# A change to a kernel

A Trainium2 kernel in raw Bass. Each change is traced through the code before it is run; then its result is given, and at the end why.

## The inputs

From the reference program:

~~~python
D_MODEL = 1024
BATCH = 1
SEQ = 256
DEPTH = 2
N_MIXERS = 2
N_RWKV_LAYERS = (DEPTH + 1) // 2
N_ATTN_LAYERS = DEPTH // 2
RMS_EPS = 1e-6
N_MOD = 6
RWKV_HEAD = 64
RWKV_HEADS = D_MODEL // RWKV_HEAD
D_DECAY_LORA = 64
D_AAA_LORA = 64
D_GATE_LORA = 128
RWKV_GN_EPS = 64e-5
N_DIRS = 2
N_SHIFT_MIX = 6
ATTN_GROUPS = ((128, 1), (512, 4), (2048, 16))
N_GROUPS = len(ATTN_GROUPS)
ATTN_HEADS = 8
ATTN_HEAD_DIM = D_MODEL // ATTN_HEADS
QKV_WIDTH = N_GROUPS * 3 * ATTN_HEADS * ATTN_HEAD_DIM
Q_BLOCK = 64
NEG_INF = -1e30
N_EXPERT_GROUPS = 4
EXPERTS_PER_GROUP = 8
TOP_K_INNER = 2
D_EXPERT = D_MODEL // 4
PLE_DIM = 256
HEAD_DIM = 64
DIFF_HEADS = 4
DSA_HEADS = 8
IDX_HEADS = 8
IDX_DIM = 64
TOPK_MAX = 256
N_GROUPS_2 = 4
TOP_K_IN_GROUP = 2
D_EXPERT_2 = 256
ROPE_THETA = 500000.0
ROT_DIM = HEAD_DIM // 4
Q_BLOCK_2 = 128
LN_EPS = 1e-5
NEG_INF_2 = -1e30
ALPHA = (2 * DEPTH) ** 0.25
BETA = (8 * DEPTH) ** -0.25
DIFF_WIDTH = DIFF_HEADS * 2 * HEAD_DIM
def setup_inputs(seed=0):
    out = dict(first_inputs(seed))
    for name, value in second_inputs(seed + 1).items():
        if name != "x":
            out[name + "_2"] = value
    return out
def setup_inputs(seed=0):
    import zlib
    import numpy as np
    out = dict(_drawn_inputs(seed))
    spreads = {}
    factors = {'norm_tm_g': 3.221,
     'rw_ln_w': 4.915,
     'rw_ln_b': 5.738,
     'moe_router_g_b': 4.126,
     'moe_router_e_b': 4.551,
     'diff_subln_g_2': 8.0,
     'ln1_g_2': 3.022,
     'ln1_b_2': 2.935,
     'b_route_group_2': 8.0,
     'b_route_expert_2': 6.328,
     'ln2_g_2': 3.303,
     'ln2_b_2': 3.112}
    for name, (base, spread) in spreads.items():
        noise = np.random.default_rng([zlib.crc32(name.encode()), seed]).standard_normal(out[name].shape)
        drawn = base * np.exp(spread * noise) if base else spread * noise
        out[name] = __import__('jax').numpy.asarray(drawn.astype(out[name].dtype))
    for name, factor in factors.items():
        out[name] = (out[name] * factor).astype(out[name].dtype)
    return out
~~~

## The kernel

This version passes the check below. Parts that the changes do not touch are left out, as marked.

~~~python
import math
from contextlib import ExitStack
import numpy as np
import concourse.bass as bass
from concourse import mybir
F32 = mybir.dt.float32
I32 = mybir.dt.int32
ALU = mybir.AluOpType
ACT = mybir.ActivationFunctionType
X = mybir.AxisListType.X
MUL, ADD, SUB, MAX = ALU.mult, ALU.add, ALU.subtract, ALU.max
P = 128
T, D = 256, 1024
TILES = T // P
K8 = D // P
DEPTH = 2
SLOTS, SLOT = 12, 2048
BESIDE = range(16, 22)
KEPT = (BESIDE[0] - SLOTS) * SLOT
# ... lines 20 to 24 left out
HALF = 512
# ... lines 26 to 31 left out
EXPERTS = N_GROUPS * PER_GROUP
F = 256
ROUNDS, WIDE = 11, 4
CAP = P // WIDE
EX = (WIDE - 1) * ROUNDS
# ... lines 37 to 40 left out
W_IN_HALVES = [SEG["dq"], SEG["dk"], SEG["dv"], SEG["sq"], SEG["sk"], SEG["sv"]] + [SEG["ga"] + j * HALF for j in range(4)]
# ... lines 42 to 45 left out
ALPHA = (2 * DEPTH) ** 0.25
# ... lines 47 to 49 left out
        self.sem, self.base = sem, 0
# ... lines 51 to 54 left out
class Chain:
    def __init__(self, sem):
        self.sem, self.n = sem, 0
    def mark(self, ins):
        self.n += 1
        ins.then_inc(self.sem, 1)
    def link(self, eng, ins):
        self.mark(ins)
# ... lines 63 to 66 left out
    def take(self, n):
        assert self.at + n <= self.width, (self.at + n, self.width)
        v = self.buf[:, self.at:self.at + n]
        self.at += n
        return v
class Core:
    pass
def plan_streams(a):
# ... lines 75 to 80 left out
    def moe(layer, i, gate, up, down):
# ... lines 82 to 85 left out
        def first(q, ws=range(WIDE - 1)):
            for e, w in ((w * ROUNDS + q, w) for w in ws):
                if e < EXPERTS:
                    for half, v in enumerate((g, u)):
                        units.append(v[e])
                        tags.append((f"{'gu'[half]}{layer}", e))
                        places.append(("first", (WIDE - 1) * q + w, half))
        def second(q, ws=range(WIDE - 1)):
            for e, w in ((w * ROUNDS + q, w) for w in ws):
                if e < EXPERTS:
                    units.append(d[e])
                    tags.append((f"d{layer}", e))
                    places.append(("second", (WIDE - 1) * q + w, 0))
        first(0)
        first(1, (1, 2))
        second(1, (1, 2))
# ... lines 102 to 109 stand in the diff
    def conditions(i, spans):
        return jobs(a["ada_w"][i], [(j * D, D) for j in spans])
    def woven(name, main, i, places, each):
        side = conditions(i, LATER)
        units, tags = [], []
        for m, u in enumerate(main):
            units.append(u)
            tags.append((name, m))
            for _ in range(each if m in places else 0):
# ... lines 119 to 123 left out
    for i in range(DEPTH):
# ... lines 125 to 139 left out
    for i in range(DEPTH):
        plan.append(("taken", SCRATCH))
        plan.append((f"win{i}", jobs(a["w_in_2"][i], [(SEG["iq"], SEG["ga"] - SEG["iq"])]) +
                     jobs(a["w_in_2"][i], [(c0, HALF) for c0 in W_IN_HALVES], per=4)))
# ... lines 144 to 149 left out
        units = moe(DEPTH + i, i, a["w_exp_gate_2"], a["w_exp_up_2"], a["w_exp_down_2"])
        plan += [(f"moe{DEPTH + i}", *(v[:6] for v in units)), ("hold", 0), (f"moe{DEPTH + i}", *(v[6:] for v in units))]
    return plan
def make_core(nc, ctx, a):
# ... lines 154 to 162 left out
    k.gate_row = sb("gate_rows", [P, 2, D])
# ... lines 164 to 169 left out
    k.ada_cols = sb("condition_columns", [P, DEPTH, 8, K8])
    k.desc = sb("descending", [P, PER_GROUP])
    k.places = sb("places", [P, PLACES])
    k.stat = sb("statistics", [P, 64])
    k.cos = sb("cos", [P, TILES, ROT // 2])
    k.sin = sb("sin", [P, TILES, ROT // 2])
    k.ps = ctx.enter_context(nc.psum_tensor("ps", [P, 8, HALF], F32))
    def sem(name):
        return ctx.enter_context(nc.semaphore(name))
    k.landed = [sem(f"slot_landed{s}") for s in range(BESIDE.stop)]
    k.used, k.used_second = sem("units_used"), sem("second_layers_used")
# ... lines 181 to 184 left out
        Signal(sem(n)) for n in ("small_landed", "early_landed", "router_landed", "stored"))
# ... lines 186 to 189 left out
        Signal(sem(n)) for n in ("ada_read", "ada_made", "ada_moved", "ada_rows", "lora_landed", "norm_ready", "ada_landed"))
# ... lines 191 to 193 left out
        Signal(sem(name)) for name in (
            "columns_moved", "rotated", "turned_in", "features_moved", "index_made", "index_moved", "units_scored",
            "units_scaled", "units_exp", "units_mixed", "units_turned", "units_moved", "units_valued", "units_out",
            "branch_ready"))
# ... lines 198 to 202 left out
    (k.slots_built, k.gated_built, k.taken, k.taken_act, k.taken_vec, k.turned, k.hidden_moved, k.gated_moved, k.silu_ready,
     k.hidden_ready, k.out_half, k.out_moved0, k.out_moved1) = (
        Signal(sem(name)) for name in (
            "slots_built", "gated_built", "tokens_taken", "taken_by_scalar", "taken_by_vector", "turned", "hidden_moved",
            "gated_moved", "silu_ready", "hidden_ready", "out_half", "out_moved0", "out_moved1"))
    (k.route_logits, k.route_turned, k.route_ranks, k.route_steps, k.route_exp, k.route_rows, k.route_constants,
     k.embed_turned, k.embed_ready, k.gates_ready) = (
        Signal(sem(name)) for name in (
            "route_logits", "route_turned", "route_ranks", "route_steps", "route_exponents", "route_rows", "route_constants",
            "embed_turned", "embed_ready", "gates_ready"))
    k.over_landed = [sem(f"overflow_landed{i}") for i in range(2 * DEPTH)]
    k.over_turn = [sem(f"overflow_turn{i}") for i in range(2 * DEPTH)]
# ... lines 215 to 222 left out
        Signal(sem(name)) for name in ("squares_ready", "bonus_ready", "variance_ready", "roots_ready",
                                       "output_ready"))
    k.plan, k.starts, k.stops, n = [], {}, [], 0
    k.slots, k.last, k.rounds, ring = [], [-1] * BESIDE.stop, [0] * BESIDE.stop, range(SLOTS)
    k.at, k.freed, k.turn = {}, [], {}
    for name, units, *tags in plan_streams(a):
# ... lines 229 to 242 left out
        def take(at, sem_, count):
            k.slots.append((at, k.last[at], k.rounds[at]))
            k.last[at] = len(k.slots) - 1
            k.rounds[at] += 1
            k.freed.append((sem_, count))
        if len(tags) == 2:
            layer = int(name[3:])
            if layer not in k.turn:
                age = lambda at: k.last[at]
                k.turn[layer] = (sorted(range(0, 8, 2), key=age) + [*BESIDE[0:4:2]],
                                 sorted(range(8, SLOTS), key=age) + [*BESIDE[4:]])
            for kind, m, half in tags[1]:
                if kind == "first":
                    take(k.turn[layer][0][m % 6] + half, k.used, start + 2 * m + half + 1)
                else:
                    take(k.turn[layer][1][m % 6], k.used_second, EXPERTS * layer + m + 1)
# ... lines 259 to 278 left out
def ahead(k, sp, end, most=None):
# ... lines 280 to 283 left out
    if most is not None:
# ... lines 285 to 299 left out
def project_tokens(k, pe, units, xT, rows, width, set_, per=2, ready=None, tile_done=None, tiles=(0, 1), release=None):
    halves = [(0, min(HALF, width))] + ([(HALF, width - HALF)] if width > HALF else [])
    for u in range(rows // per):
        landed(k, pe, units[u])
        if ready is not None:
            ready(u)
        w = unit(k, units[u], width, per)
        def product(kk, tile):
            s = per * u + kk
            for h, (c0, n) in enumerate(halves):
                mm = pe.matmul(k.ps[:, set_ * 4 + tile * 2 + h, 0:n], xT[:, s, tile * P:(tile + 1) * P],
                               w[:, kk, c0:c0 + n], start=(s == 0), stop=(s == rows - 1))
                if release is not None and (kk, tile, h) == (0, 0, 0) and release(u):
                    mm.then_inc(k.used, release(u))
            return mm
        if tile_done is None or u + 1 < rows // per:
# ... lines 316 to 325 left out
def project_features(k, pe, units, xT, rows, set_, ready=None, release=None):
    for u in range(rows // 2):
        landed(k, pe, units[u])
        if ready is not None:
            ready(u)
        w = unit(k, units[u], D)
        for kk in range(2):
            s = 2 * u + kk
            for m in range(K8):
# ... lines 335 to 337 left out
                if release is not None and (kk, m) == (0, 0) and release(u):
# ... lines 339 to 353 left out
        mm = pe.matmul(k.ps[:, bank_, m * K8 + s:m * K8 + s + 1], acc[:, s:D:K8], ones, start=True, stop=True)
    mm.then_inc(k.ada_made.sem, 1)
def condition_rows(k, pe, acc, bank_):
    ones = k.desc[:, PER_GROUP - 1:PER_GROUP].to_broadcast([P, P])
    for h in range(2):
        mm = pe.matmul(k.ps[:, bank_ + h, :], ones, acc[:, h * HALF:(h + 1) * HALF], start=True, stop=True)
    mm.then_inc(k.ada_made.sem, 1)
def condition_halves(k, pe, acc, bank_):
    ones = k.desc[:, PER_GROUP - 1:PER_GROUP].to_broadcast([P, 32])
    for h in range(2):
        mm = pe.matmul(k.ps[32 * h:32 * h + 32, bank_, :], ones, acc[:, h * HALF:(h + 1) * HALF], start=True, stop=True,
# ... lines 365 to 369 left out
def condition_out(k, link, vec, i, norm, bank_, m, spans):
    for n, j in enumerate(spans):
        src = k.mod[:, j, :] if bank_ is None else k.ps[:, bank_, (m + n) * K8:(m + n + 1) * K8]
# ... lines 373 to 376 left out
def load_gate_bias(k, eng, i, rows, landed_):
    for g in range(2):
        for h in range(2):
            c0, r = (3 * g + 2) * D + h * HALF, 32 * (2 * g + h)
            eng.dma_start(rows[r:r + 1, :], k.a["ada_b"][i:i + 1, c0:c0 + HALF]).then_inc(landed_.sem, 16)
def add_gate_bias(vec, link, acc, rows, g):
    for h in range(2):
        r, c = 32 * (2 * g + h), slice(h * HALF, (h + 1) * HALF)
# ... lines 385 to 408 left out
def opening_phase(k, b):
# ... lines 410 to 428 left out
    for i in range(DEPTH):
# ... lines 430 to 434 left out
    with k.nc.Block() as block:
# ... lines 436 to 442 left out
        def _(pool):
            link = lambda ins: k.pool_chain.link(pool, ins)
# ... lines 445 to 461 left out
        def _(pe):
# ... lines 463 to 469 left out
            for m in range(4, 8):
                landed(k, pe, n0 + m)
                w = unit(k, n0 + m, D)
                for kk in range(2):
                    s = 2 * (m - 4) + kk
                    for h in range(2):
                        r = 32 * (2 * kk + h)
                        mm = pe.matmul(k.ps[r:r + 32, 5, :], k.cond[:, s:s + 1].to_broadcast([P, 32]),
                                       w[:, kk, h * HALF:(h + 1) * HALF], start=(m == 4), stop=(m == 7),
# ... lines 479 to 483 left out
            for s in range(K8):
                for h in range(2):
                    mm = pe.matmul(k.ps[h * CH:(h + 1) * CH, 4, K8 + s:K8 + s + 1], accs[1][:, s:HALF:K8], pick[:, h:h + 1],
# ... lines 487 to 489 left out
        def _(vec):
            link = lambda ins: k.vec_chain.link(vec, ins)
# ... lines 492 to 527 left out
            link(vec.tensor_copy(accs[1][:, 0:HALF], k.ps[:, 5, :]))
# ... lines 529 to 544 left out
        def _(act):
            link = lambda ins: k.act_chain.link(act, ins)
# ... lines 547 to 589 left out
def to_features_phase(k, src, dst, rows, end, norm=None, loaded=0, first=None):
# ... lines 591 to 594 left out
    with k.nc.Block() as block:
# ... lines 596 to 613 left out
        def _(pe):
# ... lines 615 to 621 left out
            transposes(k, pe, src if norm is None else xn, rows, 0).then_inc(k.pe_done.sem, 1)
# ... lines 623 to 658 left out
def residual_phase(k, name, xT, which, first=()):
# ... lines 660 to 695 left out
def v3(ap, a, n):
    return ap.rearrange("p (a n) -> p a n", a=a)
STAGES = tuple(2 ** s for s in range(1, int(math.log2(CH)) + 1))
FS = 256
# ... lines 700 to 752 left out
def rwkv_project_phase(k, b):
# ... lines 754 to 759 left out
    with k.nc.Block() as block:
# ... lines 761 to 768 left out
        def _(act):
# ... lines 770 to 772 left out
            for j, dst in enumerate((b.rT, b.kT, b.v)):
# ... lines 774 to 777 left out
                act.activation(dst, bank(k, 4 * (j % 2), 4).rearrange("p (t d) -> p t d", t=dst.shape[1]),
                               ACT.Copy).then_inc(k.act_done.sem, 1)
            act.wait_ge(k.ada_made.sem, k.ada_made.at(4))
            act.activation(k.gate_row[:, :, :], v3(bank(k, 4, 4), 2, D), ACT.Copy).then_inc(k.ada_moved.sem, 1)
# ... lines 782 to 784 left out
            act.activation(b.ta, k.ps[:, 1, 0:T], ACT.Copy).then_inc(k.act_done.sem, 1)
# ... lines 786 to 913 left out
def rwkv_jobs():
    place, made, moved, settled, turn = {}, [0, 0], [0, 0], {}, 0
# ... lines 916 to 934 left out
def rwkv_mix_phase(k, b):
# ... lines 936 to 956 left out
    extra = c.take(2 * TILES * FS)
# ... lines 958 to 998 left out
    with k.nc.Block() as block:
# ... lines 1000 to 1241 left out
        def _(act):
# ... lines 1243 to 1248 left out
            def move_bonus(n):
                job_made(act, "bonus", 0, n)
                act.activation(bonus[:, n % 3], job_bank("bonus", 0, n)[:, 0:16], ACT.Copy).then_inc(move_done("bonus", 0, n), 1)
# ... lines 1252 to 1258 left out
            def move_tokens(kind, z, n):
                job_made(act, kind, z, n)
                dst = {"at": aw[:, z, :, 0], "bt": lq[:, z, :, 2], "kt": ktok[:, z]}[kind]
                act.activation(dst.rearrange("p (q o) n -> p q o n", q=2),
                               job_bank(kind, z, n).rearrange("p (o q n) -> p q o n", q=2, n=CH),
                               ACT.Copy).then_inc(move_done(kind, z, n), 1)
            def move_inverse(z, n, i):
                products(act, z, n, at_inv(i))
                act.activation(inv[:, z].rearrange("p o n -> p (o n)"), k.ps[:, 4 * z + 1, :],
                               ACT.Copy).then_inc(k.inverse_ready[z].sem, 1)
# ... lines 1269 to 1271 left out
            def move_inverse_t(n, i):
                products(act, 1, n, at_invt(i))
                act.activation(invT[:, 1].rearrange("p o n -> p (o n)"), k.ps[:, 4, :],
                               ACT.Copy).then_inc(k.inverse_t_ready[1].sem, 1)
# ... lines 1276 to 1280 left out
            for n in range(NB):
# ... lines 1282 to 1318 left out
                for z in range(2):
                    products(act, z, n, MV)
                    act.activation(aw[:, z, :, 1], v3(k.ps[:, 4 * z + 2, :], 8, CH), ACT.Copy).then_inc(k.values_ready[z].sem, 1)
                for z in range(2):
                    products(act, z, n, W)
                    act.activation(wg[:, z, 4:8].rearrange("p o w n -> p (o w n)"), k.ps[:, 4 * z + 1, :],
                                   ACT.Copy).then_inc(k.solved_ready[z].sem, 1)
                for z in range(2):
# ... lines 1327 to 1330 left out
                    for par in range(2):
                        act.activation(y[:, z, par], k.ps[:, 4 * z + par, 0:256].rearrange("p (m t n) -> p m t n", m=2, t=TILES),
                                       ACT.Copy).then_inc(k.output_copied[z].sem, 1)
            finish_roots(NB - 1)
        @block.vector
        def _(vec):
# ... lines 1337 to 1386 left out
            def finish_squares(n):
                link(vec.tensor_tensor(extra, ysb, ysb, MUL))
            def finish_variances(n):
                link(vec.tensor_reduce(var, per_head(extra), X, ADD))
# ... lines 1391 to 1402 left out
            def finish_extra(n):
                job_moved(vec, "bonus", 0, n)
                for z in range(2):
                    mark(vec.tensor_tensor(extra.rearrange("p (z t h n) -> p z t h n", z=2, t=TILES, n=HN)[:, z],
# ... lines 1407 to 1410 left out
            def finish_sum(n):
                link(vec.tensor_tensor(ysb, ysb, extra, ADD))
            def finish_gates(n):
                for z in range(2):
                    job_made(vec, "gate", z, n)
                    vec.tensor_tensor(ysb[:, z * HALF:(z + 1) * HALF], ysb[:, z * HALF:(z + 1) * HALF], job_bank("gate", z, n),
# ... lines 1417 to 1448 left out
            def move_factors(n, z):
                products(vec, z, n, G)
                both = k.ps[:, 4 * z:4 * z + 2, :].rearrange("p c (o w n) -> p c o w n", w=2, n=CH)
                one = id2.rearrange("p (c o n) -> p c o n", c=1, o=1).to_broadcast([P, 2, 4, CH])
                vec.tensor_tensor(phi[:, z], both[:, :, :, 1], one, ADD).then_inc(k.factors_ready[z].sem, 1)
                right = arts[:, n % 2, z, 1].rearrange("p (o c n) -> p c o n", c=2, n=CH)
                vec.tensor_tensor(out_of[:, z], both[:, :, :, 0], right, ADD).then_inc(k.factors_ready[z].sem, 1)
# ... lines 1456 to 1545 left out
def router_loads(k, i):
# ... lines 1547 to 1550 left out
    if i < DEPTH:
# ... lines 1552 to 1557 left out
    else:
        j = i - DEPTH
# ... lines 1560 to 1564 left out
def load_router(k, eng, i):
    if i < 2 * DEPTH:
        for dst, src in router_loads(k, i):
            eng.dma_start(dst, src).then_inc(k.router_landed.sem, 16)
def route_parts(k, i, logits_at, ranks_at):
    a = k.a
    first = i < DEPTH
    NR = N_GROUPS + EXPERTS
    c = Carver(k.region, k.region_w)
    k.key, k.gate = (c.take(ROUNDS * TILES * WIDE).rearrange("p (q t w) -> p q t w", q=ROUNDS, t=TILES) for _ in range(2))
    k.over = v3(c.take(TILES * EXPERTS), EXPERTS, TILES)
    k.count = c.take(1).bitcast(I32)
    k.spare = v3(c.take(2 * ROUNDS), 2, ROUNDS).bitcast(I32)
    k.xm = c.take(TILES * D).rearrange("p (t s m) -> p t s m", t=TILES, s=K8)
    k.moe_end = c.at
    before, ones, weigh = (c.take(P) for _ in range(3))
# ... lines 1581 to 1584 left out
    largest, spare = c.take(ROUNDS), v3(c.take(2 * ROUNDS), 2, ROUNDS)
# ... lines 1586 to 1591 left out
    m0, mm, pg, m1, m2, ex, w1, w2 = (cols[:, j, :] for j in range(8))
# ... lines 1593 to 1614 left out
    def ranks(pe):
        pe.wait_ge(k.route_steps.sem, k.route_steps.at(3))
        pe.wait_ge(k.route_constants.sem, k.route_constants.at(1))
        if first:
# ... lines 1619 to 1624 left out
    def start_sums(pe):
        pe.wait_ge(k.route_steps.sem, k.route_steps.at(4))
        for b in range(4):
            pe.matmul(k.ps[:, b, :], k.ident[:, :] if first else weigh, k.x[:, b // 2, (b % 2) * HALF:(b % 2 + 1) * HALF],
                      start=True, stop=True)
    def copy_rows(act):
        for tile in range(TILES):
            k.act_chain.mark(act.activation(k.xm[:, tile], k.x[:, tile].rearrange("p (m s) -> p s m", s=K8), ACT.Copy))
        act.wait_ge(k.act_chain.sem, k.act_chain.n)
    def move_rows(act):
        act.wait_ge(k.route_turned.sem, k.route_turned.at(1))
        act.activation(k.xm.rearrange("p t s m -> p (t s m)"), bank(k, 4, 4), ACT.Copy).then_inc(k.route_rows.sem, 1)
# ... lines 1637 to 1641 left out
    def constants(pool):
        link = lambda ins: k.pool_chain.link(pool, ins)
        link(pool.memset(ones, 1.0))
        if not first:
# ... lines 1646 to 1653 left out
        link(pool.iota(order_.bitcast(I32), pattern=[[1, WIDE - 1], [0, ROUNDS]], base=0, channel_multiplier=0))
        for z in range(2):
            for w in range(WIDE - 1):
                for odd in range(2):
                    link(pool.memset(slots_of[:, z, w * ROUNDS + odd:(w + 1) * ROUNDS:2], float(k.turn[i][z][3 * odd + w])))
        pool.sem_inc(k.route_constants.sem, 1)
    def choose(vec):
        link = lambda ins: k.vec_chain.link(vec, ins)
# ... lines 1662 to 1681 left out
        link(vec.scalar_tensor_tensor(out=e2, in0=oh1, scalar=-BIG, in1=sel, op0=MUL, op1=ADD))
# ... lines 1683 to 1711 left out
        link(vec.scalar_tensor_tensor(out=above, in0=totals, scalar=float(WIDE), in1=order_, op0=MUL, op1=ADD))
        link(vec.tensor_reduce(largest, by_round(above), X, MAX))
        link(vec.tensor_tensor(by_round(pick), by_round(above),
                               largest.rearrange("p (q a) -> p q a", a=1).to_broadcast([P, ROUNDS, WIDE - 1]), ALU.is_equal))
        link(vec.tensor_tensor(theirs, slots_of, each(pick), MUL))
        link(vec.tensor_reduce(spare, theirs.rearrange("p z (w q) -> p z q w", w=WIDE - 1), X, ADD))
        link(vec.tensor_copy(k.spare, spare))
# ... lines 1719 to 1722 left out
        link(vec.scalar_tensor_tensor(out=other, in0=other, scalar=float(CAP), in1=each(pick), op0=SUB, op1=MUL))
        link(vec.tensor_reduce(k.key[:, :, :, 0], by_round(other), X, ADD))
        link(vec.tensor_scalar(limit, pick, float(CAP), float(CAP), MUL, ADD))
# ... lines 1726 to 1731 left out
    def close():
# ... lines 1733 to 1735 left out
        if first:
# ... lines 1737 to 1821 left out
    k.act_done.close(2)
def experts_phase(k, i, extra=None):
    a = k.a
    j = i % DEPTH
    wg, wu, wd = ((a["moe_w_gate"], a["moe_w_up"], a["moe_w_down"]) if i < DEPTH else
                  (a["w_exp_gate_2"], a["w_exp_up_2"], a["w_exp_down_2"]))
    wg = wg[j].rearrange("g e (p k) f -> (g e) p (k f)", k=K8)
    wu = wu[j].rearrange("g e (p k) f -> (g e) p (k f)", k=K8)
    wd = wd[j].rearrange("g e (p r) n -> (g e) p (r n)", r=2)
# ... lines 1831 to 1839 stand in the diff
    c.at = KEPT
    over_w = v3(c.take(3 * SLOT), 3, SLOT)
    over_silu, over_hid, over_hidT = (v3(c.take(TILES * F), TILES, F) for _ in range(3))
    landed_, turn_ = k.over_landed[i], k.over_turn[i]
    OVER_STEPS = 7
    def experts_of(q):
        return [e for e in range(q, EXPERTS, ROUNDS)]
    def slot(kind, e, width=1):
        at = k.slots[k.at[f"{kind}{i}", e]][0] * SLOT
# ... lines 1849 to 1854 left out
    seconds_used = lambda q: EXPERTS * i + min((WIDE - 1) * (q + 1), EXPERTS)
    def wait_pair(eng, sig, q):
        eng.wait_ge(sig.sem, sig.at(q + 1))
    def first_layer_done(eng, q):
        eng.wait_ge(k.used, firsts_used(q))
    def column(v, q):
        return v[:, q].rearrange("p t (w n) -> p t w n", n=1).to_broadcast([P, TILES, WIDE, CAP])
    def overflow(eng, body):
        count = eng.value_load(k.count[0:1, 0:1], min_val=0, max_val=T)
# ... lines 1864 to 1866 left out
    with k.nc.Block() as block:
        @block.sync
        def _(sp):
            def general(e):
                sp.wait_ge(turn_, OVER_STEPS * e + 1)
                for m, w in enumerate((wg, wu, wd)):
                    sp.dma_start(over_w[:, m], w[bass.ds(e, 1)].rearrange("a p n -> p (a n)")).then_inc(landed_, 16)
# ... lines 1874 to 1878 left out
        def _(pe):
            def general(e):
# ... lines 1881 to 1893 left out
                                          k.ident[:, :])
                mm.then_inc(turn_, 1)
                pe.wait_ge(turn_, OVER_STEPS * e + 7)
                w = v3(over_w[:, 2], 2, D)
                for r in range(2):
                    for tile in range(TILES):
                        for h in range(2):
                            mm = pe.matmul(k.ps[:, 2 * tile + h, :], over_hidT[:, r, tile * P:(tile + 1) * P],
                                           w[:, r, h * HALF:(h + 1) * HALF], start=False, stop=True, skip_group_check=True)
# ... lines 1903 to 1908 stand in the diff
                                       slots[:, tile].rearrange("p w n -> p (w n)"), start=(tile == 0), stop=(tile == 1))
                    if s % 4 == 3:
                        mm.then_inc(k.taken.sem, 1)
            def taken_out(q):
                wait_pair(pe, k.taken_act, q)
                wait_pair(pe, k.taken_vec, q)
            def turn(q, hidden, slots_):
                if hidden:
                    wait_pair(pe, k.hidden_ready, q)
                    for r in range(2):
                        mm = pe.transpose(k.ps[:, 7, r * P:(r + 1) * P], hid[:, r:F:2], k.ident[:, :])
                if slots_:
                    wait_pair(pe, k.gated_built, q + 1)
                    if q >= 0:
                        wait_pair(pe, k.gated_moved, q)
                    for tile in range(TILES):
                        mm = pe.transpose(k.ps[:, 7, T + tile * P:T + (tile + 1) * P],
                                          gated[:, tile].rearrange("p w n -> p (w n)"), k.ident[:, :])
                mm.then_inc(k.turned.sem, 1)
            numbered = k.store[:, 0:BESIDE.stop * SLOT].rearrange("p (m x) -> p m x", x=SLOT)
            spare = {}
            def first_layer(q):
                spare[q] = [pe.value_load(k.spare[0:1, z, q:q + 1], min_val=0, max_val=BESIDE.stop - 2 + z) for z in range(2)]
                taken_out(q)
                if q:
                    wait_pair(pe, k.hidden_ready, q - 1)
                wait_slots(pe, "gu", q)
                es = experts_of(q)
                for s in range(K8):
                    for w in range(WIDE):
                        both = (numbered[:, bass.ds(spare[q][0], 2)] if w == 0 else
                                v3(slot("g", es[min(w, len(es)) - 1], 2), 2, SLOT))
                        mm = pe.matmul(v3(k.ps[w * CAP:(w + 1) * CAP, 6, :], 2, F), xe[:, q % 2, s, w],
                                       both[:, :, s * F:(s + 1) * F], start=(s == 0), stop=(s == K8 - 1), skip_group_check=True)
                mm.then_inc(k.used, 2 * len(es))
            def second_layer(q):
                wait_pair(pe, k.hidden_moved, q)
# ... lines 1946 to 1960 stand in the diff
                        mm.then_inc(k.out_half.sem, 1)
                mm.then_inc(k.used_second, len(es))
            def scatter(q):
# ... lines 1964 to 1984 stand in the diff
        def _(act):
            def general(e):
                act.wait_ge(turn_, OVER_STEPS * e + 2)
                act.activation(over_silu, v3(k.ps[:, 4, :], TILES, F), ACT.Silu).then_inc(turn_, 1)
# ... lines 1989 to 2003 stand in the diff
            def general(e):
                vec.wait_ge(turn_, OVER_STEPS * e + 3)
                vec.tensor_tensor(over_hid, v3(k.ps[:, 5, :], TILES, F), over_silu, MUL).then_inc(turn_, 1)
                vec.wait_ge(turn_, OVER_STEPS * e + 4)
                gate = k.over[:, bass.ds(e, 1)].rearrange("p a (t n) -> p (a t) n", n=1)
                if i < DEPTH:
                    down = v3(over_w[:, 2], 2, D)
                    vec.tensor_tensor(down, down, k.gate_row[:, 1:2, :].to_broadcast([P, 2, D]), MUL)
                vec.tensor_tensor(over_hid, over_hid, gate.to_broadcast([P, TILES, F]), MUL).then_inc(turn_, 1)
                vec.wait_ge(turn_, OVER_STEPS * e + 6)
                vec.tensor_copy(over_hidT, v3(k.ps[:, 6, :], 2, T)).then_inc(turn_, 1)
                vec.wait_ge(turn_, OVER_STEPS * e + 8)
            def build(q):
                ids = k.places[:, 0:CAP].rearrange("p (a b n) -> p a b n", a=1, b=1).to_broadcast([P, TILES, WIDE, CAP])
                if q:
                    wait_pair(vec, k.turned, q - 1)
                vec.tensor_tensor(slots, ids, column(k.key, q), ALU.is_equal).then_inc(k.slots_built.sem, 1)
                wait_pair(vec, k.slots_built, q)
                vec.tensor_tensor(gated, slots, column(k.gate, q), MUL).then_inc(k.gated_built.sem, 1)
            def move_gated(q):
                wait_pair(vec, k.turned, q)
                vec.tensor_copy(gatedT[:, q % 2], k.ps[:, 7, T:2 * T]).then_inc(k.gated_moved.sem, 1)
# ... lines 2026 to 2031 stand in the diff
            build(1)
            for q in range(ROUNDS):
                wait_pair(vec, k.silu_ready, q)
# ... lines 2035 to 2055 stand in the diff
    for sig in (k.slots_built, k.gated_built, k.hidden_moved, k.gated_moved,
                k.silu_ready, k.hidden_ready, k.out_half, k.out_moved0, k.out_moved1):
        sig.close(ROUNDS)
    k.taken.close(2 * ROUNDS)
    k.taken_act.close(ROUNDS)
    k.taken_vec.close(ROUNDS)
    k.turned.close(ROUNDS + 1)
def moe_sums_phase(k):
    with k.nc.Block() as block:
# ... lines 2065 to 2068 left out
        def _(act):
            k.act_chain.link(act, act.activation(k.x[:, 1], bank(k, 2, 2), ACT.Copy))
def qkv_phase(k, b):
    qkv, ada = ([k.at[name, m] for m in range(n)] for name, n in (("qkv", 36), ("ada1", 16)))
    accs = (k.gate_row[:, 0], k.gate_row[:, 1]) * 2
# ... lines 2074 to 2078 left out
    gate_bias = c.take(HALF)
# ... lines 2080 to 2083 left out
    halves = m.take(HALF)
    apart = b.away[:, len(GROUPS) - 1]
    with k.nc.Block() as block:
# ... lines 2087 to 2093 left out
        def _(vec):
            link = lambda ins: k.vec_chain.link(vec, ins)
# ... lines 2096 to 2116 left out
            for step, m in enumerate(COLUMNS + ROWS):
# ... lines 2118 to 2125 left out
                else:
                    link(vec.tensor_copy(k.gate_row[:, step - 2], bank(k, 0 if step == 2 else 4, 2)))
# ... lines 2128 to 2158 left out
        def _(act):
            load_gate_bias(k, act, 1, gate_bias, k.lora_landed)
            for n, (g, j) in enumerate(jobs):
# ... lines 2162 to 2164 left out
                act.activation(dst, v3(src, dst.shape[1], dst.shape[2]), ACT.Copy,
# ... lines 2166 to 2174 left out
def dilated_phase(k, b):
# ... lines 2176 to 2186 left out
    with k.nc.Block() as block:
        @block.tensor
        def _(pe):
# ... lines 2190 to 2195 left out
            def turned(h):
# ... lines 2197 to 2219 left out
            for h in range(AH):
                turned(h)
# ... lines 2222 to 2226 left out
        def _(act):
# ... lines 2228 to 2234 left out
            for h in range(AH):
                if h:
                    act.wait_ge(k.values_made.sem, k.values_made.at(h))
                for tile in range(TILES):
                    act.wait_ge(k.probs_turned[tile].sem, k.probs_turned[tile].at(h + 1))
                    k.act_chain.mark(act.activation(pT[:, 0:2, tile], v3(bank(k, 5 + tile), 2, T), ACT.Copy))
                k.act_chain.link(act, act.activation(pT[:, 2], v3(bank(k, 7), TILES, T), ACT.Copy))
# ... lines 2242 to 2245 left out
        def _(vec):
            link = lambda ins: k.vec_chain.link(vec, ins)
# ... lines 2248 to 2274 left out
def norm_columns(k, i):
    a = k.a
    return {DEPTH - 1: (a["final_g"],), DEPTH: (a["ln2_g_2"][0], a["ln2_b_2"][0])}.get(i, ())
# ... lines 2278 to 2290 left out
def move_normed_act(k, act, n, bank0):
    act.wait_ge(k.columns_landed.sem, k.columns_landed.at(16 * n))
    act.wait_ge(k.pe_done.sem, k.pe_done.at(1))
    for s in range(K8 // 2, K8):
        t = k.ps[:, bank0 + s // 2, (s % 2) * T:(s % 2 + 1) * T]
        if n == 2:
            ins = act.activation(k.xT[:, s, :], t, ACT.Identity, scale=k.scale_col[:, 0, s:s + 1], bias=k.scale_col[:, 1, s:s + 1])
        else:
            ins = act.activation(k.xT[:, s, :], t, ACT.Copy, scale=k.scale_col[:, 0, s:s + 1])
        k.act_chain.mark(ins)
    act.wait_ge(k.act_chain.sem, k.act_chain.n)
def move_normed_vec(k, vec, n, bank0):
    vec.wait_ge(k.columns_landed.sem, k.columns_landed.at(16 * n))
    vec.wait_ge(k.pe_done.sem, k.pe_done.at(1))
    for s in range(K8 // 2):
        t = k.ps[:, bank0 + s // 2, (s % 2) * T:(s % 2 + 1) * T]
        if n == 2:
            ins = vec.tensor_scalar(k.xT[:, s, :], t, k.scale_col[:, 0, s:s + 1], k.scale_col[:, 1, s:s + 1], MUL, ADD)
        else:
            ins = vec.tensor_scalar(k.xT[:, s, :], t, k.scale_col[:, 0, s:s + 1], None, MUL)
        k.vec_chain.mark(ins)
    vec.wait_ge(k.vec_chain.sem, k.vec_chain.n)
def rms_rows_phase(k, gain):
# ... lines 2314 to 2316 left out
    with k.nc.Block() as block:
# ... lines 2318 to 2324 left out
        def _(act):
            act.dma_start(k.gate_row[:, 0], gain.partition_broadcast(P)).then_inc(k.rows_landed.sem, 16)
# ... lines 2327 to 2329 left out
            act.activation(k.x[:, 1], k.x[:, 1], ACT.Copy, scale=ss[:, 1:2]).then_inc(k.act_done.sem, 2)
            move_normed_act(k, act, 1, 4)
        @block.vector
        def _(vec):
            link = lambda ins: k.vec_chain.link(vec, ins)
# ... lines 2335 to 2348 left out
def layer_norm_phase(k, gain, bias, n_used, product=None, embed=None, at=0, features=False):
# ... lines 2350 to 2352 left out
    if features:
        row, off = k.gate_row[:, 0], k.gate_row[:, 1]
    plain = product is not None or features
    mean, var, minus = k.stat[:, 0:TILES], k.stat[:, TILES:2 * TILES], k.stat[:, 2 * TILES:2 * TILES + 1]
    def sums(tile):
        return bank(k, 2 * tile, 2) if product is None else k.x[:, tile]
    with k.nc.Block() as block:
        @block.sync
        def _(sp):
            ahead(k, sp, n_used if embed is None else embed.end)
        @block.tensor
        def _(pe):
            if product is not None:
# ... lines 2366 to 2369 left out
        def _(act):
            link = lambda ins: k.act_chain.link(act, ins)
            act.dma_start(row, gain.partition_broadcast(P)).then_inc(k.rows_landed.sem, 16)
            act.dma_start(off, bias.partition_broadcast(P)).then_inc(k.rows_landed.sem, 16)
            if product is not None:
                load_columns(k, act, (gain, bias))
            if embed is not None:
                embed.load(act)
            if product is None:
# ... lines 2379 to 2381 left out
            link(act.activation(sq1, sums(1), ACT.Copy, accum_out=minus))
            link(act.activation(minus, minus, ACT.Copy, scale=-1.0 / D))
# ... lines 2384 to 2387 left out
            if plain:
                act.wait_ge(k.vec_done.sem, k.vec_done.at(3))
                act.activation(k.x[:, 1], k.x[:, 1], ACT.Copy, scale=var[:, 1:2]).then_inc(k.act_done.sem, 1)
# ... lines 2391 to 2393 left out
        def _(vec):
            link = lambda ins: k.vec_chain.link(vec, ins)
            mark = k.vec_chain.mark
            for tile in reversed(range(TILES)):
                if tile == 0 or product is None:
# ... lines 2399 to 2401 left out
                if product is not None and tile == 1:
# ... lines 2403 to 2405 left out
            if product is not None:
# ... lines 2407 to 2433 left out
    if product is not None:
# ... lines 2435 to 2453 left out
def second_front_phase(k, b, i):
# ... lines 2455 to 2479 left out
    def score(tile, w=None):
        c0 = T if tile == 0 else 0
        return k.ps[:, 4:6, c0:c0 + keys(tile)] if w is None else k.ps[:, 4 + w, c0:c0 + keys(tile)]
    def weights(tile):
        return v3(k.ps[:, 7 - tile, 0:2 * keys(tile)], 2, keys(tile))
    with k.nc.Block() as block:
# ... lines 2486 to 2497 left out
        def _(pe):
            def quarter(q):
                j, c = q // 4, q % 4
                per, width = (2, SEG["ga"] - SEG["iq"]) if j == 0 else (4, HALF)
# ... lines 2502 to 2506 left out
                for kk in range(2):
                    s_ = 2 * c + kk
                    row = w[:, s_ % per]
                    for tile in range(TILES):
                        x = k.xT[:, s_, tile * P:(tile + 1) * P]
                        mm = pe.matmul(k.ps[:, 2 * (j % 2) + tile, :], x, row[:, 0:HALF], start=(s_ == 0), stop=(s_ == K8 - 1))
                        if j == 0:
                            mm = pe.matmul(k.ps[:, 4, tile * P:tile * P + width - HALF], x, row[:, HALF:width],
# ... lines 2515 to 2526 left out
            def index_scores(tile):
# ... lines 2528 to 2530 left out
                for hd in range(SH):
# ... lines 2532 to 2534 left out
                    mm = pe.matmul(k.ps[:, 4 + (1 + tile) * par + at // HALF, at % HALF:at % HALF + keys(tile)],
# ... lines 2536 to 2609 left out
        def _(act):
# ... lines 2611 to 2613 left out
            def columns_out(j):
# ... lines 2615 to 2624 left out
                if c0 < SEG["ga"]:
                    ins = act.activation(b.h[:, :, c0:c0 + HALF], src, ACT.Copy)
                else:
                    g, c0 = divmod(c0 - SEG["ga"], D)
                    ins = act.activation(b.sg[:, g, :, c0:c0 + HALF], src, ACT.Sigmoid)
                ins.then_inc(k.columns_moved.sem, 1)
            def features_out(count, bank0, slot0, slots):
                for g in range(0, slots, 2):
                    n = min(2, slots - g)
                    act.wait_ge(k.turned_in.sem, k.turned_in.at(count + g // 2 + 1))
                    act.activation(b.f[:, slot0 + g:slot0 + g + n], v3(k.ps[:, bank0 + g // 2, 0:n * T], n, T),
                                   ACT.Copy).then_inc(k.features_moved.sem, 1)
# ... lines 2637 to 2682 left out
        def _(vec):
# ... lines 2684 to 2736 left out
            def unit_out(u):
                vec.wait_ge(k.units_valued.sem, k.units_valued.at(u + 1))
                src = v3(k.ps[:, 7, T:2 * T], TILES, P)
                if u < DH:
                    ins = vec.tensor_copy(b.ya[:, :, u * P:(u + 1) * P], src)
                else:
                    dst = b.yb[:, :, (u - DH) * P:(u - DH + 1) * P]
                    ins = vec.tensor_tensor(dst.rearrange("p t (w n) -> p t w n", w=2),
# ... lines 2745 to 2747 left out
                ins.then_inc(k.units_out.sem, 1)
# ... lines 2749 to 2836 left out
def second_layer_phases(k, i):
# ... lines 2838 to 2871 left out
    def load(act):
        act.dma_start(p_tok, a["p_2"][i, 0].rearrange("(t p) d -> p t d", p=P)).then_inc(k.early_landed.sem, 16)
        act.wait_ge(k.embed_turned.sem, k.embed_turned.at(1))
        act.activation(pT, v3(k.ps[:, 4, :], 2, T), ACT.Copy).then_inc(k.embed_ready.sem, 1)
# ... lines 2876 to 2954 left out
~~~

## The check

Each version is built for the chip and then run in the instruction-level simulator with its race detector on. The run must end, and the outputs must be finite and agree with the reference within bounds. A version can fail by a data race, a semaphore race, a deadlock, NaN or inf, wrong values, a read of memory that it has not written, or a refusal by the build. The simulator fills memory that was never written with NaN and refuses most reads of bytes that still belong to an earlier tile.

## Change 1, to the kernel above

~~~diff
--- before.py
+++ after.py
@@ -102,8 +102,10 @@
         first(1, (0,))
         second(0)
         second(1, (0,))
+        first(2)
         for q in range(2, ROUNDS):
-            first(q)
+            if q + 1 < ROUNDS:
+                first(q + 1)
             second(q)
         assert len(units) == 3 * EXPERTS
         return units, tags, places
@@ -1831,9 +1833,9 @@
     n0 = k.starts[f"moe{i}"]
     c = Carver(k.region, k.region_w, k.moe_end)
     slots, gated = (c.take(TILES * P).rearrange("p (t w n) -> p t w n", t=TILES, w=WIDE) for _ in range(2))
-    gatedT = v3(c.take(2 * T), 2, T)
+    gatedT = v3(c.take(3 * T), 3, T)
     silu_out, hid = c.take(F), c.take(F)
-    hidT = v3(c.take(2 * P), 2, P)
+    hidT = c.take(2 * 2 * P).rearrange("p (b r n) -> p b r n", b=2, r=2)
     out = c.take(D)
     xe = c.take(2 * K8 * P).rearrange("p (b s w n) -> p b s w n", b=2, s=K8, w=WIDE)
     assert c.at <= KEPT
@@ -1903,6 +1905,9 @@
                 mm.then_inc(turn_, 1)
             def take_tokens(q):
                 wait_pair(pe, k.slots_built, q)
+                if q > 2:
+                    wait_pair(pe, k.out_moved0, q - 3)
+                    wait_pair(pe, k.out_moved1, q - 3)
                 for s in range(K8):
                     for tile in range(TILES):
                         mm = pe.matmul(k.ps[:, 4 + s // 4, (s % 4) * P:(s % 4 + 1) * P], k.xm[:, tile, s],
@@ -1946,15 +1951,16 @@
                 if q:
                     wait_pair(pe, k.out_moved0, q - 1)
                     wait_pair(pe, k.out_moved1, q - 1)
-                taken_out(min(q + 1, ROUNDS - 1))
+                taken_out(min(q + 2, ROUNDS - 1))
                 wait_slots(pe, "d", q)
                 es = experts_of(q)
+                again = pe.value_load(k.spare[0:1, 1, q:q + 1], min_val=0, max_val=BESIDE.stop - 1)
                 for h in range(2):
                     for r in range(2):
                         for w in range(WIDE):
-                            both = (numbered[:, bass.ds(spare[q][1], 1)].rearrange("p a (z x) -> p (a z) x", z=2) if w == 0 else
+                            both = (numbered[:, bass.ds(again, 1)].rearrange("p a (z x) -> p (a z) x", z=2) if w == 0 else
                                     v3(slot("d", es[min(w, len(es)) - 1]), 2, D))
-                            mm = pe.matmul(k.ps[w * CAP:(w + 1) * CAP, 4 + h, :], hidT[:, r, w * CAP:(w + 1) * CAP],
+                            mm = pe.matmul(k.ps[w * CAP:(w + 1) * CAP, 4 + h, :], hidT[:, q % 2, r, w * CAP:(w + 1) * CAP],
                                            both[:, r, h * HALF:(h + 1) * HALF], start=(r == 0), stop=(r == 1),
                                            skip_group_check=True)
                     if h == 0:
@@ -1964,21 +1970,28 @@
                 for h, moved in enumerate((k.out_moved0, k.out_moved1)):
                     wait_pair(pe, moved, q)
                     for tile in range(TILES):
-                        pe.matmul(k.ps[:, 2 * tile + h, :], gatedT[:, q % 2, tile * P:(tile + 1) * P],
+                        pe.matmul(k.ps[:, 2 * tile + h, :], gatedT[:, q % 3, tile * P:(tile + 1) * P],
                                   out[:, h * HALF:(h + 1) * HALF], start=False, stop=True, skip_group_check=True)
             take_tokens(0)
             turn(-1, False, True)
-            for q in range(ROUNDS):
+            for q in range(ROUNDS - 1):
                 first_layer(q)
-                if q + 1 < ROUNDS:
-                    take_tokens(q + 1)
-                turn(q, True, q + 1 < ROUNDS)
-                second_layer(q)
-                scatter(q)
-                if q == 1 and extra is not None:
+                take_tokens(q + 1)
+                turn(q, True, True)
+                if q:
+                    second_layer(q - 1)
+                    scatter(q - 1)
+                if q == 2 and extra is not None:
                     for b in range(4):
                         pe.matmul(k.ps[:, b, :], k.ident[:, :], extra[:, b // 2, (b % 2) * HALF:(b % 2 + 1) * HALF],
                                   start=False, stop=True, skip_group_check=True)
+            q = ROUNDS - 1
+            first_layer(q)
+            second_layer(q - 1)
+            turn(q, True, False)
+            scatter(q - 1)
+            second_layer(q)
+            scatter(q)
             overflow(pe, general)
             pe.transpose(k.ps[:, 7, 0:P], k.ident[:, :], k.ident[:, :]).then_inc(k.used, EXPERTS)
         @block.scalar
@@ -1989,15 +2002,19 @@
             def take_tokens(q):
                 act.wait_ge(k.taken.sem, k.taken.at(2 * q + 1))
                 act.activation(xe[:, q % 2, 0:4].rearrange("p s w n -> p (s w n)"), k.ps[:, 4, :], ACT.Copy).then_inc(k.taken_act.sem, 1)
+            def move_out(q):
+                if i >= DEPTH:
+                    wait_pair(act, k.out_half, q)
+                    act.activation(out[:, 0:HALF], k.ps[:, 4, :], ACT.Copy).then_inc(k.out_moved0.sem, 1)
             take_tokens(0)
             for q in range(ROUNDS):
                 first_layer_done(act, q)
                 act.activation(silu_out, k.ps[:, 6, 0:F], ACT.Silu).then_inc(k.silu_ready.sem, 1)
                 if q + 1 < ROUNDS:
                     take_tokens(q + 1)
-                if i >= DEPTH:
-                    wait_pair(act, k.out_half, q)
-                    act.activation(out[:, 0:HALF], k.ps[:, 4, :], ACT.Copy).then_inc(k.out_moved0.sem, 1)
+                if q:
+                    move_out(q - 1)
+            move_out(ROUNDS - 1)
             overflow(act, general)
         @block.vector
         def _(vec):
@@ -2026,6 +2043,19 @@
             def take_tokens(q):
                 vec.wait_ge(k.taken.sem, k.taken.at(2 * q + 2))
                 vec.tensor_copy(xe[:, q % 2, 4:8].rearrange("p s w n -> p (s w n)"), k.ps[:, 5, :]).then_inc(k.taken_vec.sem, 1)
+            def move_hidden(q):
+                wait_pair(vec, k.turned, q + 1)
+                vec.tensor_copy(hidT[:, q % 2].rearrange("p r n -> p (r n)"), k.ps[:, 7, 0:T]).then_inc(k.hidden_moved.sem, 1)
+            def move_out(q):
+                if i < DEPTH:
+                    wait_pair(vec, k.out_half, q)
+                    vec.tensor_tensor(out[:, 0:HALF], k.ps[:, 4, :], k.gate_row[:, 1, 0:HALF], MUL).then_inc(k.out_moved0.sem, 1)
+                vec.wait_ge(k.used_second, seconds_used(q))
+                if i < DEPTH:
+                    ins = vec.tensor_tensor(out[:, HALF:D], k.ps[:, 5, :], k.gate_row[:, 1, HALF:D], MUL)
+                else:
+                    ins = vec.tensor_copy(out[:, HALF:D], k.ps[:, 5, :])
+                ins.then_inc(k.out_moved1.sem, 1)
             build(0)
             take_tokens(0)
             move_gated(0)
@@ -2035,21 +2065,14 @@
                 vec.tensor_tensor(hid, k.ps[:, 6, F:2 * F], silu_out, MUL).then_inc(k.hidden_ready.sem, 1)
                 if q + 1 < ROUNDS:
                     take_tokens(q + 1)
-                wait_pair(vec, k.turned, q + 1)
-                vec.tensor_copy(hidT.rearrange("p r n -> p (r n)"), k.ps[:, 7, 0:T]).then_inc(k.hidden_moved.sem, 1)
-                if q + 1 < ROUNDS:
+                    move_hidden(q)
                     move_gated(q + 1)
                 if q + 2 < ROUNDS:
                     build(q + 2)
-                if i < DEPTH:
-                    wait_pair(vec, k.out_half, q)
-                    vec.tensor_tensor(out[:, 0:HALF], k.ps[:, 4, :], k.gate_row[:, 1, 0:HALF], MUL).then_inc(k.out_moved0.sem, 1)
-                vec.wait_ge(k.used_second, seconds_used(q))
-                if i < DEPTH:
-                    ins = vec.tensor_tensor(out[:, HALF:D], k.ps[:, 5, :], k.gate_row[:, 1, HALF:D], MUL)
-                else:
-                    ins = vec.tensor_copy(out[:, HALF:D], k.ps[:, 5, :])
-                ins.then_inc(k.out_moved1.sem, 1)
+                if q:
+                    move_out(q - 1)
+            move_hidden(ROUNDS - 1)
+            move_out(ROUNDS - 1)
             vec.sem_inc(turn_, 1)
             overflow(vec, general)
             used_up(k, vec, n0 + 3 * EXPERTS)
~~~

### Trace

1. The hunks in order.
 - Plan: `first(2)` is hoisted and the loop emits `first(q + 1)` before `second(q)`. This touches stream slots.
 - Carving: `gatedT` goes from two to three parts, and `hidT` from one to two.
 - PE `take_tokens`: for q > 2 it waits on `out_moved0/1` of q - 3 (banks 4, 5).
 - PE `second_layer`: `taken_out(min(q + 2, ...))`, a new `again` register, and `hidT[:, q % 2, ...]`.
 - PE `scatter`: reads `gatedT[:, q % 3, ...]`. The loop runs second layer and scatter one round late, with a written-out tail.
 - Act: `move_out(q - 1)` follows the work of round q.
 - Vector: `move_hidden` into `hidT[:, q % 2]`, then `move_out` one round late.

2. Space. `KEPT` = (16 - 12) * 2048 = 8192 floats. Up to `moe_end`: 2*88 + 64 + 1 + 22 + 2048 = 2311. After it: 256 + 256 + 768 + 256 + 256 + 512 + 1024 + 2048 = 5376. The end is 7687, under 8192, so the assert holds and overflow buffers starting at `KEPT` are clear.

3. Stream order: can the loader block PE? First-layer places repeat after six, that is two rounds of three, so `first(4)` needs the use made by `first_layer(2)`. `second(2)` stands before it and needs `second_layer(0)`, which PE issues in iteration 1. `second(3)` needs `second_layer(1)`, iteration 2. Each release precedes the PE iteration that needs the load. At the end, `first(10)` precedes `second(9)` and `second(10)`, and the count stays 3 * EXPERTS. The first six units are still `first(0)`, so the `[:6]` split is unchanged. No cycle shows.

4. Banks 4 and 5. PE iteration 1: `first_layer(1)`, `take_tokens(2)`, `turn(1)`, `second_layer(0)`, `scatter(0)`. `second_layer(0)` overwrites the taken tokens of round 2. Is their evacuation waited for? `taken_out(min(2, 10))` waits on `taken_act` and `taken_vec` of round 2. Iteration 2: `take_tokens(3)` waits for `out_moved0/1` of 0. Middle, iteration 5: `take_tokens(6)` waits for round 3, the last second layer issued. Tail: `second_layer(9)` waits for taken round 10, and `second_layer(10)` for `out_moved` 9. All close.

5. Bank 7, columns 0:T, and `hidT`. `turn(q)` now overwrites the transposed hidden of q - 1 before `second_layer(q - 1)` has waited on `hidden_moved`. Vector issues `move_hidden(q - 1)` in iteration q - 1 and the multiply that raises `hidden_ready` q in iteration q. `turn(q)` waits for the latter. The Trainium skill's TensorE page calls ScalarE and VectorE strict FIFO, so the copy is ahead. In the tail, `second_layer(9)` waits on `hidden_moved` 9 before `turn(10)`. For `hidT`, `move_hidden(2)` writes part 0; vector waited for `used_second` of round 0 in `move_out(0)`. That is closed too.

6. The `again` register. It reads `k.spare[0:1, 1, q:q + 1]` with limit 21, the same element and limit as the old `spare[q][1]`. `spare[q]` still fills both entries in `first_layer`. Nothing is lost.

7. Deadlock in the skew. Vector iteration 1 waits on `turned` for turn(1), then on `out_half` or `used_second` of round 0, which PE gives after turn(1). PE iteration 2 asks for `silu`/`hidden_ready` of 1, given before. `scatter(0)` waits for `out_moved1` 0, given by vector in iteration 1. Act iteration 1 raises `silu_ready` 1 and `taken_act` 2 before `move_out(0)`. The last trip works with `move_hidden(10)` waiting for eleven plus one turns: turn(-1) to turn(10) are 12. No hang.

8. `gatedT`: who writes the part that scatter reads? The reader is `gatedT[:, q % 3, tile * P:(tile + 1) * P]`. The writer, `move_gated`, stands between the hunks and is unchanged: `vec.tensor_copy(gatedT[:, q % 2], k.ps[:, 7, T:2 * T])`. Writes go to parts 0, 1, 0, 1, ...; reads come from 0, 1, 2, 0, 1, 2, .... `scatter(2)` reads part 2, which no printed line in the phase fills. `scatter(3)` reads part 0 while round 3's matrix went to part 1. Whether part 2 holds finite older bytes of `k.region` depends on left-out carvings, since the region serves earlier phases.

9. Is there also an unordered pair? `move_gated(2)` runs in vector iteration 1 and writes part 0. Its wait is `turned` for turn(1). PE issues `scatter(0)`, which reads part 0, later in that same iteration.
 For i < DEPTH, `out_moved0` of round 0 comes from vector's `move_out(0)`, which follows `move_gated(2)`. The read is ordered after the overwrite, so `scatter(0)` uses round 2's gates: ordered, but wrong.
 For i >= DEPTH, `out_moved0` comes from act: `wait_pair(act, k.out_half, q)`, then the copy. The h = 0 matmuls of `scatter(0)` wait only for that. PE's last vector waits before them are `taken_vec` 2 and `hidden_moved` 0, both raised before `move_gated(2)`. Nothing orders that copy against the h = 0 read in either direction: turn(1) lies before both. The same holds for `scatter(1)` and `move_gated(3)` on part 1.

10. With correct three-part indexing this pair would be apart: round 2 would use part 2. So the race follows from the index mismatch and stands on every schedule in phases i = 2 and 3 as a missing order.

11. Remaining: the `extra` matmuls moved to q == 2 come after `scatter(1)`, as before, and only add into banks 0 to 3. `out` is overwritten by `move_out(q)` only after `out_half` q, which PE raises behind `scatter(q - 1)`. Both close.

12. Weighing. The mismatch makes values wrong already in phases 0 and 1, but finite wrong values are compared only at the end. If part 2 were never written, the run would fail earlier, at that read; the printed lines cannot settle that, though the region is reused. The race detector meets the unordered `gatedT` write and read in phase 2, before the comparison. The forecast is a data race, with wrong values behind it.

Verdict before the run: it fails with a data race (chance of passing: 3 in 100).

### Result

The version produced NaN or inf.

~~~text
NonfiniteError: statistics has 11 nonfinite elements, 4.296875%
~~~

## Trying a fix

Step 8 found it: `move_gated` fills parts 0 and 1 of `gatedT`, while `scatter` also reads part 2, by `q % 3`. Stale bytes there spoil single token columns, so likely 11 tokens of 256, the 4.296875% of `statistics`, turn nonfinite.

~~~diff
--- before.py
+++ after.py
@@ -2040,5 +2040,5 @@
             def move_gated(q):
                 wait_pair(vec, k.turned, q)
-                vec.tensor_copy(gatedT[:, q % 2], k.ps[:, 7, T:2 * T]).then_inc(k.gated_moved.sem, 1)
+                vec.tensor_copy(gatedT[:, q % 3], k.ps[:, 7, T:2 * T]).then_inc(k.gated_moved.sem, 1)
             def take_tokens(q):
                 vec.wait_ge(k.taken.sem, k.taken.at(2 * q + 2))
~~~

Writer and reader now name the same part, and every part is written before its first read. `move_gated(q + 1)` reuses the part of round q - 2; its wait for `turn(q)` stands behind `scatter(q - 2)` in PE order, which also closes the race of step 9. Space and counts stay as they were, 7687 under 8192. What remains is a fault in the stream slots or left-out lines that the NaN hid; that weighs little. Chance of passing: 90 in 100.

The patched version passed the check.

The run confirms that one index in `move_gated` suffices in the simulator; on a chip the patched version was not run. It does not show what part 2 held: the stale bytes rest on left-out lines. The patch cures the fault and gives up nothing of the change. Taking `scatter` back to `q % 2` would not do, since `move_gated(2)` would still overwrite part 0 before `scatter(0)` had safely read it.

## Why change 1 failed

The rule comes from the code: the reader must use the part that its own round wrote, and that part may be rewritten only after the read. Before the change both sides used `q % 2`, and each round was scattered before PE issued the turn that lets its part be rewritten. A chip would be harmed too, by foreign bytes in part 2 and by other rounds' gates elsewhere, whether or not they are finite.

The trace in hindsight. Step 8 found the cause, but step 12 ranked it wrongly. It treated the values from phases 0 and 1 as finite, and allowed an earlier failure only "If part 2 were never written". Reused bytes may themselves be nonfinite, or large enough to overflow a sum of squares.

Step 9 itself showed that for `i < DEPTH` the vector queue orders `move_gated(2)` before `out_moved0` of round 0, so the missing order appears only for `i >= DEPTH`. Two whole MoE phases, each with three rounds whose `scatter` reads part 2, run before it. That order of events was printed and favoured the nonfinite stop; the older bytes were not. The race of step 9 follows from the code, but the failing run did not report it.

To carry over. When a rotating buffer gains a part, compare the modulus at every writer and reader, including lines the diff leaves alone. If a part has no writer, count its older bytes as possibly nonfinite, and rank that read ahead of a race that only later phases can meet.
